# A change to a kernel

A Trainium2 kernel in raw Bass. Each change is traced through the code before it is run; then its result is given, and at the end why.

## The inputs

From the reference program:

~~~python
D_MODEL = 1024
BATCH = 1
SEQ = 512
DEPTH = 1
CHUNK = 64
Q_BLOCK = 128
SB_HEADS = 8
SB_HEAD_DIM = 64
SB_WIDTH = SB_HEADS * SB_HEAD_DIM
HG_HEADS = 4
HG_HEAD_DIM = 128
HG_WIDTH = HG_HEADS * HG_HEAD_DIM
N_BRANCH = 2
D_FF = 4 * D_MODEL
IN_COLS = 3 * SB_WIDTH + 4 * HG_WIDTH + N_BRANCH * D_MODEL
EPS = 1e-6
DEPTH_2 = 2
GRID_W = 64
CTX_LEN = 256
N_MIXERS = 2
N_A = (DEPTH_2 + 1) // 2
N_B = DEPTH_2 // 2
MLA_HEADS = 8
QK_NOPE = 128
QK_ROPE = 64
V_DIM = 128
QK_DIM = QK_NOPE + QK_ROPE
Q_LORA = 384
KV_LORA = 256
ROPE_THETA = 10000.0
GM_CHUNK = 128
GM_GROUPS = 8
GM_HALF = 2 * D_MODEL
GM_GROUP_DIM = GM_HALF // GM_GROUPS
FFN_HIDDEN = 4 * D_MODEL
N_MOD = 6
_drawn_inputs = setup_inputs
def setup_inputs(seed=0):
    out = dict(first_inputs(seed))
    for name, value in second_inputs(seed + 1).items():
        if name != "x":
            out[name + "_2"] = value
    return out
def setup_inputs(seed=0):
    import zlib
    import numpy as np
    out = dict(_drawn_inputs(seed))
    spreads = {}
    factors = {'b_gate': 6.064,
     'lb_logits': 2.766,
     'hg_norm_g': 3.349,
     'ctx_2': 4.913,
     'norm_mix_g_2': 3.259,
     'mla_q_a_norm_2': 8.0,
     'mla_kv_a_norm_2': 8.0,
     'mla_q_norm_2': 8.0,
     'mla_k_norm_2': 8.0,
     'gm_ln_g_2': 5.454,
     'gm_ln_b_2': 24.207,
     'gm_bs_2': 5.698,
     'norm_ffn_g_2': 4.561}
    for name, (base, spread) in spreads.items():
        noise = np.random.default_rng([zlib.crc32(name.encode()), seed]).standard_normal(out[name].shape)
        drawn = base * np.exp(spread * noise) if base else spread * noise
        out[name] = __import__('jax').numpy.asarray(drawn.astype(out[name].dtype))
    for name, factor in factors.items():
        out[name] = (out[name] * factor).astype(out[name].dtype)
    return out
~~~

## The kernel

This version passes the check below. Parts that the changes do not touch are left out, as marked.

~~~python
from contextlib import ExitStack
import concourse.bass as bass
from concourse import mybir
P = 128
T = 512
TC = 256
TK = T + TC
KT = 8
NC4 = T // P
SB_HEADS = 8
HG_HEADS = 4
MLA_HEADS = 8
EPS = 1e-6
D_MODEL = 1024
UNIT = 1024
W_SLOTS = 4
RAW_SLOTS = 4
CHUNK_UNITS = 2
HGRN_LEVELS = (64, 32, 16, 8, 4, 2, 1)
ADA_CHUNKS = 28
# ... lines 21 to 33 left out
FIRST = {}
_at = 0
for _name, _n in STREAM:
    FIRST[_name] = _at
# ... lines 38 to 48 left out
N_VECS = _at
# ... lines 50 to 54 left out
N_CONST_A = _at
# ... lines 56 to 59 left out
N_CONST_B = _at
def build_program(nc, weights, ada, x_t, ctx_t, vecs_in, const_a, const_b, ident_in, ws_t, bs_in, out):
    ctx = ExitStack()
    with ctx:
        KB = 1024
        a0 = (nc.sbuf_base + 31) // 32 * 32
        def at(name, off, cols, dt=F32):
            return nc.alloc_sbuf_tensor_at(name, [P, cols], dt, offset=a0 + off)
# ... lines 68 to 70 left out
        XH0, HH0, HL0, H0 = 64 * KB, 96 * KB, 112 * KB, 128 * KB
        M0 = 144 * KB
        x_hi = at("x_hi", XH0, KT * T, F32R)
        x_lo = at("x_lo", XH0 + 16 * KB, KT * T, F32R)
# ... lines 75 to 82 stand in the diff
        ones = at("ones", S0, P)
        ident = at("ident", S0 + 512, P)
        neg_ones = at("neg_ones", S0 + 1024, P)
        vecs = at("vecs", S0 + 1536, N_VECS)
        mods = at("mods", S0 + 1536 + 4 * N_VECS + 12, 4 * ADA_CHUNKS)
        derived = at("derived", S0 + 1536 + 4 * N_VECS + 12 + 448, 120)
        cst_a = at("cst_a", M0, N_CONST_A)
# ... lines 90 to 108 left out
        ada_w = at("ada_w", M0, 2 * 4096)
# ... lines 110 to 112 left out
        cst_b = at("cst_b", M0, N_CONST_B)
# ... lines 114 to 119 left out
        ctxx = at("ctxx", M0 + 36 * KB, KT * TC)
# ... lines 121 to 123 left out
        kpe_sq = at("kpe_sq", M0 + 32 * KB, TK)
        q_sq = at("q_sq", M0 + 36 * KB, 3 * T)
        q_rp = at("q_rp", M0 + 42 * KB, 2 * T)
        k_sq = at("k_sq", M0 + 46 * KB, TK)
        k_r = at("k_r", M0 + 49 * KB, TK)
        q_tmp = at("q_tmp", HH0 + 24 * KB, T)
        c_hi = at("c_hi", HH0, KT * TC, F32R)
        c_lo = at("c_lo", HH0 + 8 * KB, KT * TC, F32R)
        qn = at("qn", XH0, MLA_HEADS * T)
        qr = at("qr", XH0 + 16 * KB, 4 * T)
        kr_a = at("kr_a", XH0 + 24 * KB, 2 * TK)
        kn = at("kn", HH0, MLA_HEADS * TK)
# ... lines 136 to 141 left out
        wst = at("wst", M0 + 32 * KB, KT * P)
        rs_b = at("rs_b", M0 + 36 * KB, KT * P)
        bs_b = at("bs_b", M0 + 40 * KB, KT * P)
        extra = at("extra", M0 + 44 * KB, 16 * P)
        g_u = at("g_u", M0 + 52 * KB, T)
# ... lines 147 to 159 stand in the diff
               "off_score", "off_kept", "ho_out", "ho_sq", "ho_total", "ho_log", "ho_scale", "ho_norm",
               "hg_sig", "hg_gate", "ho_high", "ho_low"]
# ... lines 162 to 171 left out
        sem = {n: ctx.enter_context(nc.semaphore(n)) for n in names}
        def v(name, j=0, n=1):
            o = VECS[name][0] + j
            return vecs[:, o:o + n]
        def tile(t, j, w=T):
            return t[:, j * w:(j + 1) * w]
        D_C, D_CC, D_LB, D_OLB, D_GAIN, D_RQ, D_AT = 0, 8, 16, 20, 24, 64, 96
        def dcol(o, n=1):
            return derived[:, o:o + n]
        def mod_col(layer, part, j):
            fb = part * KT + j
            chunk = fb // 4
            return (layer * 2 + chunk // 6) * 4 * ADA_PER_IT + (chunk % 6) * 4 + fb % 4
# ... lines 185 to 187 left out
        def mcol(c):
            return mods[:, c:c + 1]
# ... lines 190 to 194 left out
        def firsts(table):
            n, found = 0, {}
            for name, k in table:
                found[name] = n
                n += k
            found["end"] = n
# ... lines 201 to 227 stand in the diff
                for s in range(RAW_SLOTS):
                    sp.wait_ge(sem["w_ready"], r * 8 - 8 + 2 * s + 2)
                    load_chunk(r * RAW_SLOTS + s, s)
            for c in range(rounds * RAW_SLOTS, n_chunks):
                sp.wait_ge(sem["w_ready"], 2 * (c - RAW_SLOTS) + 2)
                load_chunk(c, c % RAW_SLOTS)
        @block.gpsimd
        def _(pool):
            def split_unit(u, k, first=False):
                if k % 2 == 0:
                    slot = k // 2
                    pool.wait_ge(sem["raw_in%d" % slot], (u - k) * 2 + 16)
                src = raw[:, k * UNIT:(k + 1) * UNIT]
# ... lines 241 to 257 left out
        def _(pe):
# ... lines 259 to 264 left out
            def group(dst, u, parts, first=True, last=True, new_unit=True, each=None, ready=None):
                if new_unit:
                    start_unit(u, ready)
                n = len(parts)
                for i, (j, hi, lo) in enumerate(parts):
                    if each is not None:
                        each(i)
                    m = pe.matmul(dst, w(w_hi, u, j), lo, start=first and i == 0, stop=False)
                    if new_unit and i == 0:
                        m.then_inc(sem["unit_started"], 1)
                    pe.matmul(dst, w(w_hi, u, j), hi, start=False, stop=False)
                    m = pe.matmul(dst, w(w_lo, u, j), hi, start=False, stop=last and i == n - 1)
                return m
            def a_bank(n):
                wait_pos(pe, "a_free", n - 3)
                return ps[:, n % 4, :]
            def d_bank(n):
                wait_pos(pe, "d_free", n - 1)
                return ps[:, 4 + n % 2, :]
            def x_parts(hi=x_hi, lo=x_lo, k=KT, w_=T, first_tile=0):
                return [(first_tile + j, tile(hi, j, w_), tile(lo, j, w_)) for j in range(k)]
            def stat(name, w_=T):
                i = NI[name]
# ... lines 288 to 298 stand in the diff
                    pe.wait_ge(sem["n_done"], NT[name] + i + 1)
                return each
# ... lines 301 to 326 left out
                                m.then_inc(sem["a_full"], 1)
            pe.wait_ge(sem["ones_set"], 2)
# ... lines 329 to 341 left out
                    pe.wait_ge(sem["a_free"], A["hg_f"])
# ... lines 343 to 375 left out
            def cst(name, j=0, n=P):
                if name == "neg_one":
# ... lines 378 to 383 stand in the diff
                    sb_scores(h + 1)
# ... lines 385 to 387 left out
            for j in range(4):
                group(a_bank(A["hg_f"] + j), FIRST["hg_f"] + j, x_parts()).then_inc(sem["a_full"], 1)
# ... lines 390 to 392 left out
            pe.wait_ge(sem["a_free"], A["merge"])
            pe.wait_ge(sem["d_free"], D["hg_g"])
# ... lines 395 to 402 left out
                        pe.wait_ge(sem["d_free"], D["hg_q"] + 4)
# ... lines 404 to 470 left out
            def feed_forward(name, norm, n_ff, with_ada):
                u0, a0_, d0_ = FIRST[name], A[name], D[name]
                with pe.Fori(0, 4) as it:
                    for j in range(8):
                        n = a0_ + it * 8 + j
                        pe.wait_ge(sem["a_free"], n - 3)
                        parts = x_parts()
                        group(ps[:, (a0_ + j) % 4, :], u0 + j, parts, ready=u0 + it * 16 + j,
                              each=norm_waits(norm) if j == 0 else None).then_inc(sem["a_full"], 1)
                    for j in range(8):
                        n = d0_ + it * 8 + j
                        pe.wait_ge(sem["d_free"], n - 1)
                        def hidden(i):
                            pe.wait_ge(sem["f_low"], it * 8 + n_ff * 32 + i + 1)
                        group(ps[:, 4 + (d0_ + j) % 2, :], u0 + 8 + j, x_parts(h_hi, h_lo),
                              ready=u0 + it * 16 + 8 + j, each=hidden if j == 0 else None)\
                            .then_inc(sem["d_full"], 1)
                    if with_ada:
                        pe.wait_ge(sem["ada_step"], it * 8 * ADA_PER_IT + 8 * ADA_PER_IT)
                        pe.wait_ge(sem["bank7_free"], it + 1)
                        for c in range(4 * ADA_PER_IT):
                            m = pe.matmul(ps[:, 7, c:c + 1], ada_acc[:, c * P:(c + 1) * P], ones[:, 0:1],
                                          start=True, stop=True)
                        m.then_inc(sem["ada_cols"], 1)
# ... lines 495 to 515 stand in the diff
                m = None
                for k in range(3):
                    t = 3 * b + k
                    u = FIRST["q_b"] + t // 8
                    if b == 0:
                        pe.wait_ge(sem["n_done"], NT["cq"] + k + 1)
# ... lines 522 to 527 stand in the diff
                        own = cst_b[:, CONSTS["half"][0] + hh:CONSTS["half"][0] + hh + 1]
# ... lines 529 to 548 left out
                        pe.wait_ge(sem["n_done"], NT["ck"] + 2)
                    group(dst, FIRST["k_b"] + h // 4, parts, new_unit=(h % 4 == 0 and half == 0))\
                        .then_inc(sem["a_full"], 1)
                pe.wait_ge(sem["a_free"], A["k_b"] + 2 * h + 2)
# ... lines 553 to 580 left out
                    m.then_inc(sem["a_full"], 1)
# ... lines 582 to 587 left out
                    pe.wait_ge(sem["a_free"], A["ff1"])
# ... lines 589 to 630 left out
            for j in range(KT):
                group(d_bank(D["mla_o"] + j), FIRST["mla_o"] + j, x_parts(o_hi, o_lo),
                      each=attended if j == 0 else None).then_inc(sem["d_full"], 1)
            pe.wait_ge(sem["o_low"], MLA_HEADS)
            stat("ffn0")
# ... lines 636 to 647 stand in the diff
                pe.wait_ge(sem["n_done"], NT["mix1"] + k + 1)
            token_major(FIRST["gm_v"], A["gm_v"], 4)
            for half in range(2):
                for j in range(8):
                    f = half * 8 + j
# ... lines 653 to 658 stand in the diff
                                      gv[:, c * 2048 + f * P:c * 2048 + (f + 1) * P],
                                      wst[:, (f // 2) * P:(f // 2 + 1) * P], start=True, stop=True)
                    m.then_inc(sem["d_full"], 1)
                def mixed(i, half=half):
                    pe.wait_ge(sem["gu_low"], half * 8 + i + 1)
# ... lines 664 to 673 stand in the diff
            xs = (lambda j: tile(x_hi, j), lambda j: tile(x_lo, j))
            gain = lambda n: (lambda j: dcol(D_GAIN + 8 * n + j))
# ... lines 676 to 683 stand in the diff
                       (lambda j: tile(cq_hi, j), lambda j: tile(cq_lo, j))),
                "ck": (lambda j: tile(ck_raw, j, TK), TK, 256, lambda j: v("kv_a_norm", j), None,
                       (lambda j: tile(ck_hi, j, TK), lambda j: tile(ck_lo, j, TK))),
                "ffn0": (main, T, 1024, gain(2), lambda j: mcol(mod_col(0, 3, j)), xs),
# ... lines 688 to 695 stand in the diff
            return ps[:, b:b + 2, :].rearrange("p b t -> p (b t)")
# ... lines 697 to 702 left out
        def _(act):
            def ordered(s, value):
                act.wait_ge(sem[s], value)
            def copy(out_, in_):
# ... lines 707 to 726 stand in the diff
                pieces = [(6, 0, min(w_, T))] + ([(7, T, w_)] if w_ > T else [])
                for bank, lo_, hi_ in pieces:
                    m = act.activation(n_r[:, lo_:hi_], ps[:, bank, 0:hi_ - lo_], ACT.Ln, bias=EPS,
# ... lines 730 to 738 stand in the diff
                    if shift is None:
                        m = copy(dst[0](j), t)
                    else:
                        m = act.activation(dst[0](j), t, ACT.Identity, bias=shift(j))
                    m.then_inc(sem["n_high"], 1)
            def a_tile(n):
                act.wait_ge(sem["a_full"], n + 1)
# ... lines 746 to 749 left out
            def copy_out(n, dst, scale=None):
# ... lines 751 to 753 left out
                else:
# ... lines 755 to 761 stand in the diff
                copy_out(A["sb_qk"] + 4 + j, tile(sb_k, j))
# ... lines 763 to 770 left out
                m.then_inc(sem["act_order"], 1)
                ordered("act_order", 2 * h + 1)
                act.activation(sb_e[:, :], sb_e[:, :], ACT.Exp, scale=-1.0).then_inc(sem["act_order"], 1)
# ... lines 774 to 797 left out
            act.activation(dcol(D_OLB, 4), dcol(D_LB, 4), ACT.Sigmoid, scale=-1.0).then_inc(sem["act_order"], 1)
# ... lines 799 to 805 left out
                act.activation(tile(hg_k, j), t, ACT.Sigmoid, scale=-1.0).then_inc(sem["a_free"], 1)
# ... lines 807 to 813 left out
                act.wait_ge(sem["d_free"], D["hg_q"] + j + 1)
# ... lines 815 to 835 left out
            act.dma_start(hres[:, :], x_t).then_inc(sem["x_loaded"], 16)
# ... lines 837 to 844 left out
                    act.wait_ge(sem["d_free"], D["hg_g"] + j - 1)
# ... lines 846 to 848 left out
            for j in range(KT):
                for g, name in enumerate(("gate_a", "gate_b")):
# ... lines 851 to 854 left out
                    if j >= 2:
                        act.wait_ge(sem["d_free"], D["merge"] + 2 * (j - 2) + g + 1)
                    act.activation(tile(m_t, (j % 2) * 2 + g), t, ACT.Sigmoid, bias=v(name, j))\
                        .then_inc(sem["a_free"], 1)
# ... lines 859 to 876 stand in the diff
                        act.activation(tile(f_r, j % 2), ps[:, (a0_ + j) % 4, :], ACT.Relu)\
                            .then_inc(sem["a_free"], 1)
                        act.wait_ge(sem["a_free"], n + a0_ + 1)
                        act.wait_ge(sem["d_full"], it * 8 + d0_)
                        act.activation(tile(h_hi, j), tile(f_r, j % 2), ACT.Square).then_inc(sem["f_high"], 1)
                    if with_ada:
# ... lines 883 to 896 stand in the diff
            for j in range(3):
                n = A["kv_a"] + 2 * j
# ... lines 899 to 908 stand in the diff
                t = a_tile(A["q_b"] + b)
# ... lines 910 to 918 left out
                act.activation(tile(q_sq, w_in), t, ACT.Square).then_inc(sem["a_free"], 1)
# ... lines 920 to 928 left out
                    act.activation(k_sq[:, lo_:hi_], t, ACT.Square).then_inc(sem["a_free"], 1)
# ... lines 930 to 934 left out
                    .then_inc(sem["act_order"], 1)
# ... lines 936 to 946 left out
            def at_exp(s):
# ... lines 948 to 952 left out
                act.activation(tile(at_p, s % 2, TK), ps_pair(b)[:, 0:TK], ACT.Exp,
                               bias=dcol(D_AT + 4 * (s % 2) + 1), scale=dcol(D_RQ + s),
                               accum_out=dcol(D_AT + 4 * (s % 2) + 2)).then_inc(sem["s_exp"], 1)
            def at_copy(s):
# ... lines 957 to 959 left out
                for half in range(2):
                    act.wait_ge(sem["t_full"], 2 * s + half + 1)
                    dst = at_pt[:, half * 3 * T:(half + 1) * 3 * T].rearrange("p (k t) -> p k t", k=3)
                    src = ps[:, 4 + half, 0:3 * P].rearrange("p (k t) -> p k t", k=3)
# ... lines 964 to 968 left out
            for s in range(4 * MLA_HEADS):
# ... lines 970 to 972 left out
                if s % 4 == 1 and s > 4:
# ... lines 974 to 984 stand in the diff
                    n = A["gm_v"] + cb * 4 + c
                    act.activation(gv[:, c * 2048 + cb * T:c * 2048 + (cb + 1) * T], a_tile(n), ACT.Gelu)\
                        .then_inc(sem["a_free"], 1)
# ... lines 988 to 990 left out
            act.activation(var, var, ACT.Ln, bias=EPS).then_inc(sem["gv_log"], 1)
            ordered("gv_log", 1)
            act.activation(var, var, ACT.Exp, scale=-0.5).then_inc(sem["gv_rstd"], 1)
            for half in range(2):
                for j in range(8):
                    f = half * 8 + j
                    t = a_tile(A["gm_u"] + f)
# ... lines 998 to 1001 left out
                    act.activation(g_u[:, :], t, ACT.Gelu).then_inc(sem["a_free"], 1)
                    act.wait_ge(sem["gu_mul"], f + 1)
# ... lines 1004 to 1010 stand in the diff
                act.dma_start(out[:, j * T:(j + 1) * T], tile(hres, j)).then_inc(sem["stored"], 16)
            act.wait_ge(sem["stored"], 16 * KT)
        @block.vector
        def _(dve):
            class Order:
                n = 0
            def ordered(ins):
# ... lines 1018 to 1043 stand in the diff
                    if j + 1 < k:
                        scaled(j + 1)
                    dve.wait_ge(sem["n_high"], NH[name] + j + 1)
                    high = dst[0](j).bitcast(F32)
                    if shift is None:
                        m = dve.tensor_tensor(dst[1](j), norm_t(name, j), high, ALU.subtract)
                    else:
# ... lines 1051 to 1056 stand in the diff
            dve.memset(ones[:, :], 1.0).then_inc(sem["ones_set"], 1)
            dve.memset(neg_ones[:, :], -1.0).then_inc(sem["ones_set"], 1)
# ... lines 1059 to 1065 stand in the diff
                    dve.wait_ge(sem["sp_decay"], h - 1)
                o = (h % 2) * 1280
# ... lines 1068 to 1098 left out
                dve.wait_ge(sem["a_free"], A["hg_f"] + j + 1)
# ... lines 1100 to 1104 left out
                    .then_inc(sem["d_free"], 1)
# ... lines 1106 to 1161 left out
                    .then_inc(sem["d_free"], 1)
                dve.wait_ge(sem["d_free"], D["hg_g"] + j + 1)
# ... lines 1164 to 1167 left out
            for j in range(KT):
                for g in range(2):
                    n = 2 * j + g
                    dve.wait_ge(sem["a_free"], A["merge"] + n + 1)
# ... lines 1172 to 1175 left out
                        .then_inc(sem["d_free"], 1)
                dve.wait_ge(sem["d_free"], D["merge"] + 2 * j + 2)
                dve.tensor_tensor(tile(m_t, 4), tile(m_t, 4), tile(m_t, 5), ALU.add).then_inc(sem["mg_sum"], 1)
# ... lines 1179 to 1181 left out
            def add_out(n, j, gate, bank=None):
                dve.wait_ge(sem["d_full"], n + 1)
# ... lines 1184 to 1196 stand in the diff
                        r, part = divmod(slot_no - 1, 2)
                        cvec = D_CC if r == 6 else D_C
                        acc = tile(ada_acc, r)
                        if part == 0:
                            dve.wait_ge(sem["ada_in%d" % (r % 2)], it * (64 if r % 2 == 0 else 48) + 16 * (r // 2) + 16)
                            if r == 0:
                                dve.wait_ge(sem["bank7_free"], it + 1)
# ... lines 1204 to 1213 left out
                            dve.sem_inc(sem["ada_used"], 1)
                    for j in range(8):
                        n = it * 8 + j
                        dve.wait_ge(sem["a_free"], n + a0_ + 1)
# ... lines 1218 to 1220 left out
                        dve.wait_ge(sem["f_high"], n + n_ff * 32 + 1)
# ... lines 1222 to 1224 left out
                    for j in range(8):
                        dve.wait_ge(sem["d_full"], it * 8 + d0_ + j + 1)
# ... lines 1227 to 1237 stand in the diff
                                              ("ffn0", lambda j: mod_col(0, 4, j)), ("mix1", lambda j: mod_col(1, 1, j)),
                                              ("ffn1", lambda j: mod_col(1, 4, j)))):
# ... lines 1240 to 1257 stand in the diff
                if pr:
# ... lines 1259 to 1261 left out
                dve.tensor_tensor(tile(qr, pr), tile(qr, pr), q_tmp[:, :], ALU.add).then_inc(sem["qb_rope"], 1)
# ... lines 1263 to 1298 left out
                    o_low_of(s // 4 - 1)
# ... lines 1300 to 1312 stand in the diff
                dve.scalar_tensor_tensor(extra[:, f * P:(f + 1) * P], rs_b[:, g * P:(g + 1) * P], v("ln_b", f),
                                         bs_b[:, g * P:(g + 1) * P], ALU.mult, ALU.add)\
                    .then_inc(sem["gm_extra"], 1)
            dve.wait_ge(sem["a_free"], A["gm_u"])
# ... lines 1317 to 1330 left out
            for half in range(2):
                for j in range(8):
# ... lines 1333 to 1336 left out
                    src = ps[:, 4 + n % 2, :].rearrange("p (c t) -> p c t", c=NC4)
# ... lines 1338 to 1340 left out
                                             ALU.mult, ALU.add).then_inc(sem["d_free"], 1)
                    dve.wait_ge(sem["d_free"], n + 1)
                    dve.wait_ge(sem["a_free"], A["gm_u"] + f + 1)
# ... lines 1344 to 1346 left out
                    dve.tensor_tensor(g_s[:, :], g_t[:, :], g_u[:, :], ALU.mult).then_inc(sem["gu_mul"], 1)
                    dve.wait_ge(sem["gu_high"], f + 1)
                    dve.tensor_tensor(tile(h_lo, j), g_s[:, :], tile(h_hi, j).bitcast(F32), ALU.subtract)\
# ... lines 1350 to 1357 stand in the diff
def _pack(tiles):
# ... lines 1359 to 1416 left out
    chunks, bias = [], []
    for it in range(4):
# ... lines 1419 to 1453 left out
        for half in (0, 32):
# ... lines 1455 to 1465 left out
    half = np.stack([np.arange(P) < 64, np.arange(P) >= 64], 1)
    b = np.concatenate([rot, np.cos(ang), np.sin(ang), half], 1).astype(np.float32)
    return np.ascontiguousarray(a), np.ascontiguousarray(b), np.eye(P, dtype=np.float32)
def _arrays(inputs):
    import numpy as np
    ada, ada_bias = _ada(inputs)
    ca, cb, ident = _constants()
# ... lines 1473 to 1493 left out
~~~

## The check

Each version is built for the chip and then run in the instruction-level simulator with its race detector on. The run must end, and the outputs must be finite and agree with the reference within bounds. A version can fail by a data race, a semaphore race, a deadlock, NaN or inf, wrong values, a read of memory that it has not written, or a refusal by the build. The simulator fills memory that was never written with NaN and refuses most reads of bytes that still belong to an earlier tile. The race detector takes semaphore waits and drains, with what follows from them, as order. Queue order serves between TensorE's matmuls and transposes, except in the row-tile case below; on another engine it does not order a compute instruction's write after an earlier compute instruction's read, whatever the distance. It also counts as data races, when nothing orders them, two engines on one PSUM bank and 32-partition quadrant, reads included; two matmuls from different row tiles of one tiling mode into one bank and quadrant; and two Pool instructions in which different Q7 cores both read or both write the same 16 partitions, the cores being counted from each operand's start partition. A wait on an engine's compute instruction covers its earlier compute instructions. Most reads of SBUF or PSUM bytes last written under another tensor's name are refused, padding included.

## Change 1, to the kernel above

~~~diff
--- before.py
+++ after.py
@@ -75,8 +75,13 @@
         h_hi = at("h_hi", HH0, KT * T, F32R)
         h_lo = at("h_lo", HL0, KT * T, F32R)
         hres = at("hres", H0, KT * T)
-        n_sq = at("n_sq", HL0, 2 * TK)
-        n_acc = at("n_acc", HL0 + 6 * KB, TK)
+        n_sq = at("n_sq", M0 + 54 * KB, 2 * T)
+        n_acc = at("n_acc", M0 + 58 * KB, T)
+        l_sq = at("l_sq", HL0, 2 * TK)
+        l_acc = at("l_acc", HL0 + 6 * KB, TK)
+        g_sq = at("g_sq", M0 + 46 * KB, 2 * T)
+        g_acc = at("g_acc", M0 + 50 * KB, T)
+        g_x = at("g_x", HL0, 2 * T)
         n_r = at("n_r", HL0 + 9 * KB, TK)
         n_t = at("n_t", HL0 + 12 * KB, 2 * T)
         S0 = M0 + 60 * KB
@@ -147,13 +152,14 @@
         g_t = at("g_t", M0 + 54 * KB, T)
         g_s = at("g_s", M0 + 56 * KB, T)
         g_st = at("g_st", M0 + 58 * KB, 64)
-        bs_row = at("bs_row", M0 + 52 * KB, KT * P)
+        bs_row = at("bs_row", M0, KT * P)
         ps = ctx.enter_context(nc.psum_tensor("ps", [P, 8, T], F32))
         names = (
-            ["raw_in%d" % i for i in range(RAW_SLOTS)]
+            ["raw_in%d" % i for i in range(RAW_SLOTS)] + ["x_in%d" % i for i in range(4)]
             + ["split_turn", "w_high", "w_ready", "unit_started", "a_full", "a_free", "d_full", "d_free"]
-            + ["x_loaded", "small_loaded", "ones_set", "act_order", "dve_order"]
+            + ["x_loaded", "vecs_loaded", "small_loaded", "ones_set", "act_order", "dve_order"]
             + ["n_squared", "n_added", "n_total", "n_log", "n_scale", "n_scaled", "n_high", "n_done"]
+            + ["g_squared", "g_added", "g_inverse", "g_sum", "g_log", "g_scale", "final_done"]
             + ["sp_scores", "sp_log", "sp_soft", "sp_decay", "sp_weights", "sp_out", "sp_high", "sp_low"]
             + ["hp_zero", "lb_diff", "lb_ready", "silu_c", "silu_done", "hf_sig", "hf_f", "hf_k", "hf_qs", "hf_log", "hf_b"]
             + ["lv_diff", "lv_exp", "lv_pair", "lv_score", "lv_kept", "off_diff", "off_exp", "ho_ready",
@@ -201,27 +207,31 @@
             return found
         A = firsts(A_TILES)
         D = firsts(D_TILES)
-        NORMS = [("norm1", 8), ("norm2", 8), ("final", 8), ("mix0", 8), ("ctx", 8), ("cq", 3), ("ck", 2),
+        NORMS = [("norm1", 8), ("norm2", 8), ("final", 8), ("ctx", 8), ("cq", 3), ("ck", 2),
                  ("ffn0", 8), ("mix1", 8), ("ffn1", 8)]
         NSQ = firsts([(n, k - 1) for n, k in NORMS])
         NT = firsts(NORMS)
         NI = {n: i for i, (n, _) in enumerate(NORMS)}
+        def squares_at(name):
+            return (l_sq, l_acc) if name in ("cq", "ck") else (n_sq, n_acc)
         def wait_pos(eng, s, value):
             if not isinstance(value, int) or value > 0:
                 eng.wait_ge(sem[s], value)
         block = ctx.enter_context(nc.Block())
         @block.sync
         def _(sp):
-            sp.dma_start(hres[:, :], x_t).then_inc(sem["x_loaded"], 16)
+            for i in range(4):
+                sp.dma_start(hres[:, 2 * i * T:2 * (i + 1) * T], x_t[:, 2 * i * T:2 * (i + 1) * T])\
+                    .then_inc(sem["x_in%d" % i], 16)
             def load_chunk(c, slot):
                 sp.dma_start(raw[:, slot * 2 * UNIT:(slot + 1) * 2 * UNIT], weights[c, :, :])\
                     .then_inc(sem["raw_in%d" % slot], 16)
-            load_chunk(0, 0)
-            sp.dma_start(vecs[:, :], vecs_in).then_inc(sem["small_loaded"], 16)
-            sp.dma_start(ident[:, :], ident_in).then_inc(sem["small_loaded"], 16)
-            sp.dma_start(cst_a[:, :], const_a).then_inc(sem["small_loaded"], 16)
-            for c in range(1, RAW_SLOTS):
+            sp.dma_start(vecs[:, :], vecs_in).then_inc(sem["vecs_loaded"], 16)
+            for c in range(RAW_SLOTS):
                 load_chunk(c, c)
+                if c == 1:
+                    sp.dma_start(ident[:, :], ident_in).then_inc(sem["small_loaded"], 16)
+                    sp.dma_start(cst_a[:, :], const_a).then_inc(sem["small_loaded"], 16)
             n_chunks = (N_UNITS + 1) // CHUNK_UNITS
             rounds = n_chunks // RAW_SLOTS
             with sp.Fori(1, rounds) as r:
@@ -288,11 +298,14 @@
                 pe.wait_ge(sem["n_added"], NSQ[name] + dict(NORMS)[name] - 1)
                 if i:
                     pe.wait_ge(sem["n_scale"], i)
+                acc = squares_at(name)[1]
+                m = pe.matmul(ps[:, 6, 0:min(w_, T)], ones[:, :], acc[:, 0:min(w_, T)], start=True, stop=True)
                 if w_ > T:
-                    pe.matmul(ps[:, 6, :], ones[:, :], n_acc[:, 0:T], start=True, stop=True)
-                    m = pe.matmul(ps[:, 7, 0:w_ - T], ones[:, :], n_acc[:, T:w_], start=True, stop=True)
-                else:
-                    m = pe.matmul(ps[:, 6, 0:w_], ones[:, :], n_acc[:, 0:w_], start=True, stop=True)
+                    m = pe.matmul(ps[:, 7, 0:w_ - T], ones[:, :], acc[:, T:w_], start=True, stop=True)
+                if name == "final":
+                    pe.wait_ge(sem["bank7_free"], 5)
+                    pe.wait_ge(sem["g_added"], KT - 1)
+                    m = pe.matmul(ps[:, 7, :], ones[:, :], g_acc[:, :], start=True, stop=True)
                 m.then_inc(sem["n_total"], 1)
             def norm_waits(name):
                 def each(i):
@@ -378,6 +391,7 @@
                     return neg_ones[:, :]
                 o = CONSTS[name][0] + j
                 return cst_a[:, o:o + n]
+            pe.wait_ge(sem["small_loaded"], 32)
             sb_scores(0)
             for h in range(SB_HEADS):
                 if h + 1 < SB_HEADS:
@@ -495,21 +509,20 @@
             stat("norm2")
             feed_forward("ff0", "norm2", 0, True)
             stat("final")
-            stat("mix0")
+            for j in range(3):
+                group(a_bank(A["q_a"] + j), FIRST["q_a"] + j, x_parts(), each=norm_waits("final") if j == 0 else None)\
+                    .then_inc(sem["a_full"], 1)
             stat("ctx", TC)
-            for j in range(3):
-                group(a_bank(A["q_a"] + j), FIRST["q_a"] + j, x_parts(), each=norm_waits("mix0") if j == 0 else None)\
-                    .then_inc(sem["a_full"], 1)
             for j in range(3):
                 n = A["kv_a"] + 2 * j
                 group(a_bank(n), FIRST["kv_a"] + j, x_parts()).then_inc(sem["a_full"], 1)
                 group(a_bank(n + 1)[:, 0:TC], FIRST["kv_a"] + j, x_parts(c_hi, c_lo, w_=TC), new_unit=False,
                       each=norm_waits("ctx") if j == 0 else None).then_inc(sem["a_full"], 1)
+                if j == 0:
+                    stat("cq")
             pe.wait_ge(sem["kpe_scaled"], 1)
             pe.wait_ge(sem["cstb_loaded"], 16)
             pe.matmul(ps[:, 4, :], cst_b[:, 0:P], kpe[:, TC:TK], start=True, stop=True).then_inc(sem["kpe_rot"], 1)
-            stat("cq")
-            stat("ck", TK)
             for b in range(12):
                 pr, w_in = b // 3, b % 3
                 dst = a_bank(A["q_b"] + b)
@@ -522,6 +535,8 @@
                     m = group(dst, u, [(t % 8, tile(cq_hi, k), tile(cq_lo, k))], first=k == 0, last=k == 2,
                               new_unit=t % 8 == 0)
                 m.then_inc(sem["a_full"], 1)
+                if b == 2:
+                    stat("ck", TK)
                 if w_in == 2:
                     pe.wait_ge(sem["a_free"], A["q_b"] + 3 * pr + 3)
                     for hh in range(2):
@@ -636,12 +651,12 @@
             feed_forward("ff1", "ffn0", 1, False)
             stat("mix1")
             pe.wait_ge(sem["gm_loaded"], 32)
+            pe.wait_ge(sem["d_free"], D["gm_u"])
             for i in range(2):
-                pe.wait_ge(sem["n_scale"], NI["mix1"] + 1)
-                pe.matmul(ps[:, 6 + i, :], ones[:, :], wst[:, i * T:(i + 1) * T], start=True, stop=True)\
+                pe.matmul(ps[:, 4 + i, :], ones[:, :], wst[:, i * T:(i + 1) * T], start=True, stop=True)\
                     .then_inc(sem["gm_rows"], 1)
+            pe.wait_ge(sem["n_scale"], NI["mix1"] + 1)
             for i in range(2):
-                pe.wait_ge(sem["gm_copy"], i + 1)
                 pe.matmul(ps[:, 6 + i, :], ones[0:1, :], bs_row[0:1, i * T:(i + 1) * T], start=True, stop=True)\
                     .then_inc(sem["gm_rows"], 1)
             for k in range(KT):
@@ -653,6 +668,7 @@
                     group(a_bank(A["gm_u"] + f), FIRST["gm_u"] + half * 16 + j, x_parts()).then_inc(sem["a_full"], 1)
                     dst = d_bank(D["gm_u"] + half * 16 + j)
                     if f == 0:
+                        pe.wait_ge(sem["gm_copy"], 4)
                         pe.wait_ge(sem["gv_norm"], 4)
                     for c in range(NC4):
                         m = pe.matmul(dst[:, c * P:(c + 1) * P],
@@ -664,10 +680,9 @@
                 for j in range(8):
                     group(d_bank(D["gm_u"] + half * 16 + 8 + j), FIRST["gm_u"] + half * 16 + 8 + j,
                           x_parts(h_hi, h_lo), each=mixed if j == 0 else None).then_inc(sem["d_full"], 1)
-            pe.wait_ge(sem["gm_copy"], 4)
             stat("ffn1")
             feed_forward("ff2", "ffn1", 2, False)
-        NH = firsts([(n, 0 if n == "final" else k) for n, k in NORMS])
+        NH = NT
         NK = dict(NORMS)
         def norm_spec(name):
             main = lambda j: tile(hres, j)
@@ -676,8 +691,7 @@
             return {
                 "norm1": (main, T, 1024, lambda j: v("norm1", j), None, xs),
                 "norm2": (main, T, 1024, lambda j: v("norm2", j), None, xs),
-                "final": (main, T, 1024, lambda j: v("final", j), None, None),
-                "mix0": (main, T, 1024, gain(0), lambda j: mcol(mod_col(0, 0, j)), xs),
+                "final": (main, T, 1024, gain(0), lambda j: mcol(mod_col(0, 0, j)), xs),
                 "ctx": (lambda j: tile(ctxx, j, TC), TC, 1024, gain(1), lambda j: mcol(ctx_col(0, j)),
                         (lambda j: tile(c_hi, j, TC), lambda j: tile(c_lo, j, TC))),
                 "cq": (lambda j: tile(cq_raw, j), T, 384, lambda j: v("q_a_norm", j), None,
@@ -688,8 +702,12 @@
                 "mix1": (main, T, 1024, gain(3), lambda j: mcol(mod_col(1, 0, j)), xs),
                 "ffn1": (main, T, 1024, gain(4), lambda j: mcol(mod_col(1, 3, j)), xs),
             }[name]
+        def square_of(name, j):
+            squares, w_ = squares_at(name)[0], norm_spec(name)[1]
+            step = TK if squares is l_sq else T
+            return squares[:, ((j - 1) % 2) * step:((j - 1) % 2) * step + w_]
         def norm_t(name, j):
-            return tile(n_sq, j % 2, TK) if name == "ck" else n_t[:, (j % 2) * T:(j % 2) * T + norm_spec(name)[1]]
+            return tile(l_sq, j % 2, TK) if name == "ck" else n_t[:, (j % 2) * T:(j % 2) * T + norm_spec(name)[1]]
         seg = [0, 512, 896, 1152]
         AX_X = mybir.AxisListType.X
         def ps_pair(b):
@@ -707,20 +725,37 @@
                 return act.activation(out_, in_, ACT.Copy)
             def exp_tables():
                 act.preload_act_table_set("natural_log_exp_and_others")
+            def load_ada(chunk, slot):
+                act.dma_start(tile(ada_w, slot, 4096), ada[bass.ds(chunk, 1), :, :].rearrange("a p n -> (a p) n"))\
+                    .then_inc(sem["ada_in%d" % slot], 16)
             def norm(name, ready):
                 src, w_, feats, _, shift, dst = norm_spec(name)
                 i, k = NI[name], NK[name]
+                squares, acc = squares_at(name)
                 for j in range(k):
                     ready(j)
                     if j == 0:
                         if i:
                             act.wait_ge(sem["n_total"], i)
-                        buf = n_acc[:, 0:w_]
+                        buf = acc[:, 0:w_]
                     else:
                         if j >= 3:
                             act.wait_ge(sem["n_added"], NSQ[name] + j - 2)
-                        buf = n_sq[:, ((j - 1) % 2) * TK:((j - 1) % 2) * TK + w_]
+                        buf = square_of(name, j)
                     act.activation(buf, src(j), ACT.Square).then_inc(sem["n_squared"], 1)
+                    if name == "final":
+                        if j >= 3:
+                            act.wait_ge(sem["g_added"], j - 2)
+                        act.activation(tile(g_sq, (j - 1) % 2) if j else g_acc[:, :], src(j), ACT.Square,
+                                       scale=v("final", j)).then_inc(sem["g_squared"], 1)
+                if name == "norm2":
+                    for chunk in range(2):
+                        load_ada(chunk, chunk)
+                if name == "final":
+                    act.wait_ge(sem["ada_used"], ADA_CHUNKS + 1)
+                    act.dma_start(cst_b[:, :], const_b).then_inc(sem["cstb_loaded"], 16)
+                    act.wait_ge(sem["ada_cols"], 4)
+                    act.dma_start(ctxx[:, :], ctx_t).then_inc(sem["ctx_loaded"], 16)
                 act.wait_ge(sem["n_total"], i + 1)
                 if i:
                     act.wait_ge(sem["n_done"], NT[name])
@@ -730,9 +765,17 @@
                                        scale=1.0 / feats)
                 m.then_inc(sem["n_log"], 1)
                 ordered("n_log", i + 1)
+                if name == "final":
+                    act.activation(g_x[:, 0:T], n_r[:, 0:w_], ACT.Exp, scale=-1.0).then_inc(sem["g_inverse"], 1)
+                    ordered("g_inverse", 1)
                 act.activation(n_r[:, 0:w_], n_r[:, 0:w_], ACT.Exp, scale=-0.5).then_inc(sem["n_scale"], 1)
-                if dst is None:
-                    return
+                if name == "final":
+                    act.wait_ge(sem["g_sum"], 1)
+                    act.activation(g_x[:, T:2 * T], g_x[:, 0:T], ACT.Ln, bias=EPS, scale=1.0 / feats)\
+                        .then_inc(sem["g_log"], 1)
+                    ordered("g_log", 1)
+                    act.activation(g_x[:, T:2 * T], g_x[:, T:2 * T], ACT.Exp, scale=-0.5)\
+                        .then_inc(sem["g_scale"], 1)
                 for j in range(k):
                     act.wait_ge(sem["n_scaled"], NH[name] + j + 1)
                     t = norm_t(name, j)
@@ -755,7 +798,7 @@
                     m = act.activation(dst, t, ACT.Copy, scale=scale)
                 m.then_inc(sem["a_free"], 1)
             exp_tables()
-            norm("norm1", lambda j: (act.wait_ge(sem["x_loaded"], 16), act.wait_ge(sem["small_loaded"], 48)))
+            norm("norm1", lambda j: act.wait_ge(sem["x_in%d" % (j // 2)], 16))
             for j in range(4):
                 copy_out(A["sb_qk"] + j, tile(sb_q, j), scale=0.125)
             for j in range(4):
@@ -859,18 +902,14 @@
                 act.wait_ge(sem["mg_sum"], j + 1)
                 copy(tile(m_hi, j), tile(m_t, 4)).then_inc(sem["mg_high"], 1)
             exp_tables()
-            def load_ada(chunk, slot):
-                act.dma_start(tile(ada_w, slot, 4096), ada[bass.ds(chunk, 1), :, :].rearrange("a p n -> (a p) n"))\
-                    .then_inc(sem["ada_in%d" % slot], 16)
             def feed_forward(name, n_ff, with_ada):
                 a0_, d0_ = A[name], D[name]
-                with act.Fori(0, 4) as it:
+                def groups(it, last):
                     for j in range(8):
-                        if with_ada:
-                            r = 0 if j == 0 else (j + 1) // 2 if j % 2 else None
-                            if r is not None:
-                                act.wait_ge(sem["ada_used"], it * 7 + max(r - 2, -1) + 2)
-                                load_ada(it * 7 + r, r % 2)
+                        if with_ada and j in (3, 5, 7):
+                            r = (j + 1) // 2
+                            act.wait_ge(sem["ada_used"], it * 7 + r)
+                            load_ada(it * 7 + r, r % 2)
                         n = it * 8 + j
                         act.wait_ge(sem["a_full"], n + a0_ + 1)
                         act.wait_ge(sem["f_square"], n + n_ff * 32 + 1)
@@ -883,14 +922,16 @@
                         for r in (5, 6):
                             act.wait_ge(sem["ada_used"], it * 7 + r)
                             load_ada(it * 7 + r, r % 2)
+                        if not last:
+                            for r in (1, 0):
+                                act.wait_ge(sem["ada_used"], it * 7 + 8 - r)
+                                load_ada(it * 7 + 7 + r, r)
+                with act.Fori(0, 3) as it:
+                    groups(it, False)
+                groups(3, True)
             norm("norm2", lambda j: act.wait_ge(sem["d_free"], D["w_out"] + j + 1))
             feed_forward("ff0", 0, True)
-            act.wait_ge(sem["ada_used"], ADA_CHUNKS + 1)
-            act.dma_start(cst_b[:, :], const_b).then_inc(sem["cstb_loaded"], 16)
-            act.wait_ge(sem["ada_cols"], 4)
-            act.dma_start(ctxx[:, :], ctx_t).then_inc(sem["ctx_loaded"], 16)
-            norm("final", lambda j: act.wait_ge(sem["d_free"], D["mla_o"]))
-            norm("mix0", lambda j: act.wait_ge(sem["n_done"], NT["final"] + j + 1))
+            norm("final", lambda j: act.wait_ge(sem["d_free"], D["mla_o"] - 8 + j + 1))
             norm("ctx", lambda j: act.wait_ge(sem["ctx_loaded"], 16))
             for j in range(3):
                 copy_out(A["q_a"] + j, tile(cq_raw, j))
@@ -899,10 +940,12 @@
                 dst = kpe_raw if j == 2 else ck_raw[:, j * TK:(j + 1) * TK]
                 copy(dst[:, TC:TK], a_tile(n)).then_inc(sem["a_free"], 1)
                 copy(dst[:, 0:TC], a_tile(n + 1)[:, 0:TC]).then_inc(sem["a_free"], 1)
+                if j == 0:
+                    ordered("a_free", A["kv_a"])
+                    norm("cq", lambda j: None)
             ordered("a_free", A["q_b"])
             act.activation(kpe[:, :], kpe_raw[:, :], ACT.Copy, scale=v("k_rope")).then_inc(sem["kpe_scaled"], 1)
             act.activation(kpe_sq[:, :], kpe_raw[:, :], ACT.Square).then_inc(sem["kpe_squared"], 1)
-            norm("cq", lambda j: None)
             norm("ck", lambda j: None)
             for b in range(12):
                 pr, w_in = b // 3, b % 3
@@ -974,11 +1017,10 @@
                     o_high_of(s // 4 - 1)
             o_high_of(MLA_HEADS - 1)
             norm("ffn0", lambda j: act.wait_ge(sem["d_free"], D["mla_o"] + j + 1))
-            feed_forward("ff1", 1, False)
-            act.wait_ge(sem["d_free"], D["gm_u"])
             act.dma_start(wst[:, :], ws_t).then_inc(sem["gm_loaded"], 16)
             act.dma_start(bs_row[0:1, :], bs_in).then_inc(sem["gm_loaded"], 16)
-            norm("mix1", lambda j: None)
+            feed_forward("ff1", 1, False)
+            norm("mix1", lambda j: act.wait_ge(sem["d_free"], D["gm_u"] - 8 + j + 1))
             act.preload_act_table(ACT.Gelu)
             for cb in range(4):
                 for c in range(NC4):
@@ -1004,7 +1046,7 @@
                     act.wait_ge(sem["d_full"], D["gm_u"] + half * 16)
                     copy(tile(h_hi, j), g_s[:, :]).then_inc(sem["gu_high"], 1)
             exp_tables()
-            norm("ffn1", lambda j: act.wait_ge(sem["d_free"], D["ff2"]))
+            norm("ffn1", lambda j: act.wait_ge(sem["d_free"], D["ff2"] - 8 + j + 1))
             feed_forward("ff2", 2, False)
             for j in range(KT):
                 act.wait_ge(sem["d_free"], D["end"] - 8 + j + 1)
@@ -1018,26 +1060,36 @@
                 Order.n += 1
                 ins.then_inc(sem["dve_order"], 1)
                 dve.wait_ge(sem["dve_order"], Order.n)
-            def norm(name):
+            def add_square(name, j):
+                w_ = norm_spec(name)[1]
+                acc = squares_at(name)[1][:, 0:w_]
+                dve.wait_ge(sem["n_squared"], NT[name] + j + 1)
+                if j > 1:
+                    dve.wait_ge(sem["n_added"], NSQ[name] + j - 1)
+                dve.tensor_tensor(acc, acc, square_of(name, j), ALU.add).then_inc(sem["n_added"], 1)
+                if name == "final":
+                    dve.wait_ge(sem["g_squared"], j + 1)
+                    if j > 1:
+                        dve.wait_ge(sem["g_added"], j - 1)
+                    dve.tensor_tensor(g_acc[:, :], g_acc[:, :], tile(g_sq, (j - 1) % 2), ALU.add)\
+                        .then_inc(sem["g_added"], 1)
+            def norm(name, added=0):
                 src, w_, _, gain, shift, dst = norm_spec(name)
                 i, k = NI[name], NK[name]
-                for j in range(1, k):
-                    dve.wait_ge(sem["n_squared"], NT[name] + j + 1)
-                    if j > 1:
-                        dve.wait_ge(sem["n_added"], NSQ[name] + j - 1)
-                    sq = n_sq[:, ((j - 1) % 2) * TK:((j - 1) % 2) * TK + w_]
-                    dve.tensor_tensor(n_acc[:, 0:w_], n_acc[:, 0:w_], sq, ALU.add).then_inc(sem["n_added"], 1)
+                for j in range(added + 1, k):
+                    add_square(name, j)
                 dve.wait_ge(sem["n_scale"], i + 1)
-                if dst is None:
-                    for j in range(k):
-                        dve.scalar_tensor_tensor(src(j), src(j), gain(j), n_r[:, 0:w_], ALU.mult, ALU.mult)\
-                            .then_inc(sem["n_done"], 1)
-                    return
+                scale = n_r[:, 0:w_]
+                if name == "final":
+                    dve.tensor_tensor(g_x[:, 0:T], ps[:, 7, :], g_x[:, 0:T], ALU.mult).then_inc(sem["g_sum"], 1)
+                    dve.wait_ge(sem["g_scale"], 1)
+                    scale = g_x[:, T:2 * T]
+                    ordered(dve.tensor_tensor(scale, scale, n_r[:, :][:, 0:T], ALU.mult))
                 def scaled(j):
                     if j >= 2:
                         dve.wait_ge(sem["n_high"], NH[name] + j - 1)
                         dve.wait_ge(sem["n_done"], NT[name] + j - 1)
-                    dve.scalar_tensor_tensor(norm_t(name, j), src(j), gain(j), n_r[:, 0:w_], ALU.mult, ALU.mult)\
+                    dve.scalar_tensor_tensor(norm_t(name, j), src(j), gain(j), scale, ALU.mult, ALU.mult)\
                         .then_inc(sem["n_scaled"], 1)
                 scaled(0)
                 for j in range(k):
@@ -1051,6 +1103,10 @@
                         m = dve.scalar_tensor_tensor(dst[1](j), norm_t(name, j), shift(j), high, ALU.add,
                                                      ALU.subtract)
                     m.then_inc(sem["n_done"], 1)
+                if name == "final":
+                    for j in range(KT):
+                        dve.scalar_tensor_tensor(src(j), src(j), v("final", j), n_r[:, 0:T], ALU.mult, ALU.mult)\
+                            .then_inc(sem["final_done"], 1)
             def d_tile(n):
                 dve.wait_ge(sem["d_full"], n + 1)
                 return ps[:, 4 + n % 2, :]
@@ -1059,7 +1115,9 @@
             dve.sem_inc(sem["f_square"], 2)
             dve.sem_inc(sem["ada_used"], 1)
             dve.sem_inc(sem["bank7_free"], 1)
+            dve.wait_ge(sem["vecs_loaded"], 16)
             norm("norm1")
+            dve.wait_ge(sem["small_loaded"], 32)
             def soft(h):
                 dve.wait_ge(sem["sp_log"], h + 1)
                 if h >= 2:
@@ -1184,13 +1242,15 @@
                 src = ps[:, bank if bank is not None else 4 + n % 2, :]
                 dve.scalar_tensor_tensor(tile(hres, j), src, gate, tile(hres, j), ALU.mult, ALU.add)\
                     .then_inc(sem["d_free"], 1)
-            dve.wait_ge(sem["x_loaded"], 32)
+            dve.wait_ge(sem["x_loaded"], 16)
             for j in range(KT):
                 add_out(D["w_out"] + j, j, 1.0)
-            norm("norm2")
-            def feed_forward(name, n_ff, gate, with_ada):
+                if j >= 2:
+                    add_square("norm2", j - 1)
+            norm("norm2", KT - 2)
+            def feed_forward(name, n_ff, gate, with_ada, next_norm):
                 a0_, d0_ = A[name], D[name]
-                with dve.Fori(0, 4) as it:
+                def groups(it, last):
                     def ada_part(slot_no):
                         if not with_ada or not 1 <= slot_no <= 14:
                             return
@@ -1227,11 +1287,16 @@
                         dve.scalar_tensor_tensor(tile(hres, j), ps[:, 4 + (d0_ + j) % 2, :], gate(j), tile(hres, j),
                                                  ALU.mult, ALU.add).then_inc(sem["d_free"], 1)
                         ada_part(8 + j)
+                        if last and next_norm is not None and j >= 2:
+                            add_square(next_norm, j - 1)
                     if with_ada:
                         dve.wait_ge(sem["ada_cols"], it + 1)
                         dve.tensor_copy(mods[:, bass.ds(it * 28, 28)], ps[:, 7, 0:28]).then_inc(sem["bank7_free"], 1)
+                with dve.Fori(0, 3) as it:
+                    groups(it, False)
+                groups(3, True)
             dve.wait_ge(sem["silu_done"], 1)
-            feed_forward("ff0", 0, lambda j: 1.0, True)
+            feed_forward("ff0", 0, lambda j: 1.0, True, "final")
             dve.wait_ge(sem["bank7_free"], 5)
             ordered(dve.tensor_tensor(mods[:, :], mods[:, :], v("ada_b", 0, 4 * ADA_CHUNKS), ALU.add))
             for n, (name, cols) in enumerate((("mix0", lambda j: mod_col(0, 1, j)), ("mix0", lambda j: ctx_col(1, j)),
@@ -1240,18 +1305,19 @@
                 for j in (0, 4):
                     m = dve.scalar_tensor_tensor(dcol(D_GAIN + 8 * n + j, 4), mods[:, cols(j):cols(j) + 4], 1.0,
                                                  v(name, j, 4), ALU.add, ALU.mult)
-            m.then_inc(sem["mod_ready"], 1)
-            norm("final")
+            ordered(m)
+            dve.tensor_tensor(dcol(D_GAIN, 8), dcol(D_GAIN, 8), v("final", 0, 8), ALU.mult)\
+                .then_inc(sem["mod_ready"], 1)
             dve.wait_ge(sem["mod_ready"], 1)
-            norm("mix0")
+            norm("final", KT - 2)
             norm("ctx")
+            norm("cq")
             cos = cst_b[:, P:P + T]
             sin = cst_b[:, P + T:P + 2 * T]
             dve.wait_ge(sem["kpe_rot"], 1)
             dve.tensor_tensor(q_tmp[:, :], ps[:, 4, :], sin, ALU.mult)
             ordered(dve.tensor_tensor(kpe[:, TC:TK], kpe[:, TC:TK], cos, ALU.mult))
             dve.tensor_tensor(kpe[:, TC:TK], kpe[:, TC:TK], q_tmp[:, :], ALU.add).then_inc(sem["kpe_done"], 1)
-            norm("cq")
             norm("ck")
             for pr in range(4):
                 dve.wait_ge(sem["qb_rot"], pr + 1)
@@ -1300,13 +1366,15 @@
             o_low_of(MLA_HEADS - 1)
             for j in range(KT):
                 add_out(D["mla_o"] + j, j, mcol(mod_col(0, 2, j)))
-            norm("ffn0")
-            feed_forward("ff1", 1, lambda j: mcol(mod_col(0, 5, j)), False)
-            norm("mix1")
+                if j >= 2:
+                    add_square("ffn0", j - 1)
+            norm("ffn0", KT - 2)
+            feed_forward("ff1", 1, lambda j: mcol(mod_col(0, 5, j)), False, "mix1")
+            norm("mix1", KT - 2)
             for i in range(4):
                 dve.wait_ge(sem["gm_rows"], i + 1)
                 dst = (rs_b if i < 2 else bs_b)[:, (i % 2) * T:(i % 2 + 1) * T]
-                dve.tensor_copy(dst, ps[:, 6 + i % 2, :]).then_inc(sem["gm_copy"], 1)
+                dve.tensor_copy(dst, ps[:, 4 + i, :]).then_inc(sem["gm_copy"], 1)
             dve.wait_ge(sem["gm_copy"], 4)
             for f in range(16):
                 g = f // 2
@@ -1350,8 +1418,10 @@
                         .then_inc(sem["gu_low"], 1)
                 for j in range(8):
                     add_out(D["gm_u"] + half * 16 + 8 + j, j, mcol(mod_col(1, 2, j)))
-            norm("ffn1")
-            feed_forward("ff2", 2, lambda j: mcol(mod_col(1, 5, j)), False)
+                    if half and j >= 2:
+                        add_square("ffn1", j - 1)
+            norm("ffn1", KT - 2)
+            feed_forward("ff2", 2, lambda j: mcol(mod_col(1, 5, j)), False, None)
 def _units(w, k_tiles, m_tiles):
     t = w.reshape(k_tiles, P, m_tiles, P).transpose(2, 0, 1, 3).reshape(k_tiles * m_tiles, P, P)
     return _pack(t)
~~~

### Trace

Step 1. Hunks in order.
- n_sq/n_acc move to M0+54..60 KB; new l_sq, l_acc (HL0), g_sq, g_acc (M0+46..52 KB), g_x (HL0).
- bs_row moves to M0; new semaphores x_in0-3, vecs_loaded, g_*, final_done.
- NORMS loses mix0; squares_at picks l_* for cq and ck.
- SP: x comes in four pieces, then vecs, ident and cst_a after chunk 1.
- PE stat: reads acc by name; "final" also fills bank 7 from g_acc. small_loaded wait before sb_scores.
- PE: stat("ctx") after q_a; stat("cq") after kv_a j=0; stat("ck") after q_b b=2.
- PE: gMLP row sums in banks 4 and 5, bs_row in banks 6 and 7, gm_copy wait moved.
- norm_spec, square_of, norm_t; ACT norm with g chain, ada loads and DMAs inside.
- ACT feed_forward split into Fori(0,3) plus a last trip; cq norm moved into the kv_a loop; gMLP loads before ff1.
- DVE: add_square interleaved with add_out; fused final/mix0; cq before the kpe rotation.

Step 2. Is the ada prefetch sound? Chunks 0 and 1 are loaded after norm2's squares, whose last ready is `d_free >= D["w_out"]+8`, so PE and DVE are done with M0..M0+32 KB. In trip it, r=2 waits ada_used it*7+2: 1 initial + 7·it + chunk 0. The trailing r=1 waits it*7+7 (chunk 5 done, slot 1 free), r=0 waits it*7+8 (chunk 6 done, slot 0 free). Chunk it*7+7+r is right, and the DVE offsets 64 and 48 match 4 and 3 loads per trip. In the last trip nothing is preloaded; total 28.

Step 3. Can the last trip deadlock? DVE at j=2 runs ada_part(10), completing chunk 4 (ada_used 27), before `add_square("final", 1)`, which needs ACT. ACT's r=6 load waits 3*7+6=27, already met. It then squares tiles as d_free allows. Chunk 6 is consumed at slots 13 and 14, j=5 and 6, after its load. The wait for 29 = 1+28 and ada_cols 4 follow. PE needs bank7_free 4 for it=3 and 5 for stat("final"); DVE reaches 5 without that stat. No cycle.

Step 4. Counts of adds: add_square 1..6 in the add_out loops (j=2..7), then norm(name, 6) does 7. n_added reaches NSQ+7 and g_added reaches 7, as PE waits. ACT's j=7 waits for add 5. The counts agree.

Step 5. Fused maths: g_x low half = exp(-ln(ms+eps)) = r². Bank 7 times r² over 1024 is the mean square of the final-normed x; its inverse root times r is the scale. D_GAIN picks up v("final") after ordered(m). Correct algebraically. The final in-place hres write follows n_high waits that cover every scaled read. ctx rewrites n_r only after n_total 4, which follows DVE's ctx adds and so the final_done reads. That order holds.

Step 6. Bank 7: DVE reads it after n_scale 3, which follows n_total 3. The next bank 7 matmul in stat("ck") waits n_scale 5. In `stat`, the bank 6 matmul waits n_scale each time after the first. Clean.

Step 7. Early squares of norm2 write M0+54..60 KB while PE may still read m_hi/m_lo for later w_out tiles. The placement of those and of f_r is left out, so no finding comes from there.

Step 8. gMLP: banks 4 and 5 are written after `d_free >= D["gm_u"]`; banks 6 and 7 after n_scale of mix1. DVE copies ps[4+i] after gm_rows i+1, and PE reuses banks 4/5 after gm_copy 4. bs_row at M0 is read in stat order before rs_b use; the occupants of M0 after ff1's start are partly unseen.

Step 9. The cq/ck move. Addresses: HH0+24 KB = 120 KB, so q_tmp (512 fp32, 2 KB) is 120..122 KB. HL0 = 112 KB, so l_acc (TK = 768 fp32, 3 KB) is 118..121 KB. They share 120..121 KB whenever l_acc is used past column 512, which ck does (w_ = TK) and cq (w_ = T, 118..120 KB) does not.
DVE order now: norm("ctx"), norm("cq"), wait kpe_rot 1, write q_tmp, multiply kpe, read q_tmp with kpe_done, norm("ck").
ACT order now: norm("cq") inside the kv_a loop after j=0, the copies for j=1 and 2, `ordered("a_free", A["q_b"])`, kpe with kpe_scaled, kpe_sq with kpe_squared, norm("ck").

Step 10. What orders ACT's first ck square, which writes l_acc[:, 0:768], against the q_tmp accesses? ready is `lambda j: None`. The only wait at j=0 is `act.wait_ge(sem["n_total"], i)` with i = NI["ck"] = 5. The fifth n_total is stat("cq"), which PE issues after kv_a j=0 on cq's n_added, before PE even waits kpe_scaled. So it follows DVE's cq adds but precedes the kpe rotation. The remaining norm("cq") waits on n_done/n_scaled/n_high also precede the rotation on DVE. a_free up to A["q_b"] covers kv_a evacuations. Nothing waits on kpe_done or anything later on DVE.
In the old order, stat("cq") depended on cq's adds, which stood after the rotation on DVE, so n_total closed this pair. That edge is lost.

Step 11. Does the reverse edge exist? DVE's q_tmp write waits kpe_rot, which follows kpe_scaled, an ACT instruction ahead of the ck square. That places the rotation after kpe_scaled only, not after the square. So DVE's write and read of q_tmp and ACT's write of l_acc are concurrent on bytes 120..121 KB. ACT has only kpe_sq in front of its square, so they may truly overlap. The first ck wait on DVE's progress is j=1's consumers; even j=3 never occurs, since k=2.

Step 12. Other moved places, briefly: norm("cq") squares write l_sq over g_x after n_total 4, which covers the DVE reads of g_x. n_r over q_tmp's upper half is written in ck after n_total 6, which needs DVE's ck add after the rotation; ordered.

Step 13. Weighing: the q_tmp/l_acc pair is unordered on every schedule by printed lines. The missing order is certain. The forecast is a data race between ACT's first ck square and DVE's kpe rotation.

Verdict before the run: it fails with a data race (chance of passing: 6 in 100).

### Result

The version failed with a data race.

~~~text
RaceCondition: Single-core race (core 0)
WRITE(q_tmp_112) without proper synchronization with prior op WRITE(l_acc_60) which is Activation instruction #409, but this WRITE is only synchronized with Activation instructions through #407.
Prior Instruction I-7681 : ACT Activation wait:S[n_total]>=5 out=[dt.float32@l_acc_60_set:[[768, 128], [1, 768]]] in=[dt.float32@ck_raw_105_set:[[1536, 128], [1, 768]], 0, 1, 0] func=ActivationFunctionType.Square  update:S[n_squared]++1
Current Instruction I-10029 : DVE TensorTensor wait:S[kpe_rot]>=1 out=[dt.float32@q_tmp_112_set:[[512, 128], [1, 512]]] in=[dt.float32@ps_set+2048:[[4096, 128], [1, 512]], dt.float32@cst_b_96_set+640:[[1154, 128], [1, 512]]] op=AluOpType.mult 
~~~

## Trying a fix

Steps 9 to 11 found this fault: `WRITE(q_tmp_112)` after `kpe_rot` is DVE's rotation, and `WRITE(l_acc_60)` behind `n_total` 5 is the first ck square, Activation #409. The square must wait for `kpe_done`, which follows the rotation's last `q_tmp` read.

~~~diff
--- before.py
+++ after.py
@@ -947,5 +947,5 @@
             act.activation(kpe[:, :], kpe_raw[:, :], ACT.Copy, scale=v("k_rope")).then_inc(sem["kpe_scaled"], 1)
             act.activation(kpe_sq[:, :], kpe_raw[:, :], ACT.Square).then_inc(sem["kpe_squared"], 1)
-            norm("ck", lambda j: None)
+            norm("ck", lambda j: act.wait_ge(sem["kpe_done"], 1))
             for b in range(12):
                 pr, w_in = b // 3, b % 3
~~~

`kpe_done` comes after both the write and the read of `q_tmp`, so every ck square follows them. The rotation needs only the cq norm, `kpe_scaled` and `cstb_loaded`, all ahead of the new wait, so no cycle appears. Later `q_tmp` writes follow `n_scale` 6 and thus the ck sum. The remaining risk is a hidden fault further on, likely where left-out placements meet the moved gMLP loads or early squares. Chance of passing: 79 in 100.

The patched version passed the check.

The pass confirms that waiting for `kpe_done` closes the reported pair and that the forecast's feared hidden fault did not show; the patched version was not run on a chip. It cures the fault: the first ck square may not write `l_acc` until the rotation has read `q_tmp`. The price is the overlap of the ck squares with that rotation; the change's other parts stay. No hunk was tested alone.

## Why change 1 failed

The rule is the check's: order between these engines comes from semaphore waits and drains and what follows from them, so ACT's program order cannot hold back another engine's write. Before the change, DVE's rotation preceded cq's adds, so the count of `n_total` before the ck square covered the same bytes in `n_acc`. The Trainium skill's architecture page calls unsynced concurrent access a real hazard; a chip could corrupt the rotated key or the ck sum. That is not run.

The trace in hindsight. The forecast was right. Steps 9 and 10 decided it: the 120 to 121 KB overlap, and `n_total` 5 now preceding the rotation.

Step 11 has one loose phrase: "The first ck wait on DVE's progress is j=1's consumers". The j=1 square itself has no wait on DVE; the wait that follows DVE's add of that square is `n_total` >= 6, behind both squares. The finding stands.

Steps 7 and 8 rested on left-out placements. The patched version keeps those placements, so its pass settles both doubts for the checker.

To carry over. When a norm or other stage is moved ahead of another on one engine, list the scratch buffers whose byte ranges overlap and recheck whether each semaphore value that used to imply the later stage still does, using the widest use of each buffer.
